# A change to a kernel

A Trainium2 kernel in raw Bass. Each change is traced through the code before it is run; then its result is given, and at the end why.

## The inputs

From the reference program:

~~~python
D_MODEL = 1024
BATCH = 1
SEQ = 512
DEPTH = 1
ROPE_THETA = 500000.0
EPS = 1e-6
Q_BLOCK = 128
A_HEADS = 8
A_KV_HEADS = 2
A_HEAD_DIM = 64
A_ROT_DIM = A_HEAD_DIM // 4
IDX_HEADS = 8
IDX_DIM = 64
IDX_ROT_DIM = IDX_DIM // 4
INDEX_TOPK_MAX = 256
B_HEADS = 8
B_Q_RANK = 256
B_KV_RANK = 128
B_NOPE_DIM = 64
B_ROPE_DIM = 32
B_V_DIM = 64
D_FF = 2816
CONV_WIDTH = 3
A_Q_W = A_HEADS * A_HEAD_DIM
A_KV_W = A_KV_HEADS * A_HEAD_DIM
IDX_Q_W = IDX_HEADS * IDX_DIM
B_OUT_W = B_HEADS * B_V_DIM
IN_SPLITS = [A_Q_W, A_KV_W, A_KV_W, IDX_Q_W, IDX_DIM, IDX_HEADS,
             B_Q_RANK, B_KV_RANK, B_ROPE_DIM, D_MODEL, D_MODEL]
IN_PROJ_W = int(sum(IN_SPLITS))
IN_OFFSETS = [int(o) for o in np.cumsum(IN_SPLITS)[:-1]]
N_META = 16
GRID_W = 64
HEAD_DIM = 64
BLOCK = 128
A_HEADS_2 = 4
NA_ROWS_MAX = 8
NA_COLS = 16
C_HEADS = 8
C_KV_HEADS = 2
WINDOW = 128
T5_BUCKETS = 32
T5_MAX_DIST = 128
N_BRANCH = 3
BRANCH_W = 512
A_COLS = 3 * A_HEADS_2 * 2 * HEAD_DIM
NEG = -1e30
def setup_inputs(seed=0):
    out = dict(first_inputs(seed))
    for name, value in second_inputs(seed + 1).items():
        if name != "x":
            out[name + "_2"] = value
    return out
def setup_inputs(seed=0):
    import zlib
    import numpy as np
    out = dict(_drawn_inputs(seed))
    spreads = {}
    factors = {'norm_mix_g': 3.638,
     'idx_k_norm_g': 4.987,
     'q_a_norm_g': 8.0,
     'kv_a_norm_g': 8.0,
     'norm_ffn_g': 3.201,
     'conv_b': 5.322,
     'lambda_q2_2': 4.402,
     'lambda_k2_2': 8.0,
     'subln_gain_2': 2.935,
     'sink_logits_2': 8.0,
     'norm_ffn2_2': 3.074}
    for name, (base, spread) in spreads.items():
        noise = np.random.default_rng([zlib.crc32(name.encode()), seed]).standard_normal(out[name].shape)
        drawn = base * np.exp(spread * noise) if base else spread * noise
        out[name] = __import__('jax').numpy.asarray(drawn.astype(out[name].dtype))
    for name, factor in factors.items():
        out[name] = (out[name] * factor).astype(out[name].dtype)
    return out
~~~

## The kernel

This version passes the check below. Parts that the changes do not touch are left out, as marked.

~~~python
from contextlib import ExitStack
import math
import numpy as np
import concourse.bass as bass
from concourse import mybir
P = 128
D = 1024
SEQ = 512
META = 16
T = META + SEQ
KT = D // P
D_FF = 2816
F_TILES = D_FF // P
HALF = F_TILES // 2
# ... lines 15 to 19 left out
LINE = 2 * T - 1
# ... lines 21 to 59 left out
    def turn(period, rot, rows, first=0):
# ... lines 61 to 101 left out
SMALL = {"ik": (0, 1, 64, "idx_k_norm_g"), "cq": (1, 2, P, "q_a_norm_g"), "ckv": (3, 1, P, "kv_a_norm_g")}
SMALL_ORDER = ("ik", "cq", "ckv")
def share_tiles(items, numbers, places, apart=(), busy=()):
    tiles = [(n, k) for n in numbers for k in range(items[n][3])]
    at, out = 0, []
    for j in range(places):
        end, mine = (j + 1) * len(tiles) // places, []
# ... lines 109 to 123 left out
def work_of_front():
# ... lines 125 to 128 left out
    def dense(n, first=0, end=None):
# ... lines 130 to 169 left out
    ik, cq0, cq1 = add("ik", "I", 0), add("cq", "I", 0), add("cq", "I", 1)
# ... lines 171 to 231 left out
    at = order.index(("rope", items.index(("aq", "A1", 3, KT))))
# ... lines 233 to 258 left out
    return META + (sum(size for _, size in grid_keys(t)) if name == "B2" else P * len(seen_tiles(t)))
# ... lines 260 to 262 left out
def work_of_mixers():
# ... lines 264 to 330 left out
    for turn, (name, i) in enumerate(TURNS):
# ... lines 332 to 339 left out
        before = BRANCHES[BRANCHES.index(name) - 1] if name != "A2" else None
        for m in {0: (2,), 1: (3, 4), 2: (5,)}.get(turn, (2 * i, 2 * i + 1)):
            if before:
                numbers.append(add("branch", before, m))
# ... lines 344 to 346 left out
        opening = [None, ("vturn", 0), None, ("turn", 0), None, ("pair", 2), None, None]
        sequence = ([] if started else opening) + list(events_of(turn, name))
        started = True
        places = [x for x, e in enumerate(sequence) if e is None]
        busy = [j for j, x in enumerate(places) if x and sequence[x - 1] is not None and sequence[x - 1][0] == "turn"
                and (sequence[x - 1][1] < 16 or sequence[x - 1][1] % 2 == 0)]
        chunks = iter(share_tiles(items, numbers, len(places), WIDE, busy))
        for e in sequence:
            if e is None:
# ... lines 356 to 358 left out
    for m in range(KT):
        n = add("branch", "C2", m)
        dense(n, 0, items[n][3])
    return items, order
PAIRS, VALUES = 48, 80
UNITS = 2 * PAIRS
WIDE = ("k", "v", "kv")
# ... lines 366 to 371 left out
ITEMS, ORDER = work_of_mixers()
EARLY = 3
TURNED = {e: x for x, e in enumerate(e for e in ORDER if e[0] in ("turn", "vturn", "oturn"))}
META_TURNED = {e: x for x, e in enumerate(e for e in ORDER if e[0] == "vturn" or
# ... lines 376 to 396 left out
def grid_place(first, size):
    if size == P:
# ... lines 399 to 405 left out
    return u < 32 and u % 2 == 0
def places_in(u):
    return (0, SEQ) if real_first(u) else (META, 0)
def inverses(u):
    return u // 2 + 1 if u < 32 else u - 15
def outputs_until(v):
# ... lines 412 to 417 stand in the diff
def events(phase):
    kind = phase[0]
    if kind == "front":
        e = items(len(FRONT_ITEMS[0::2]), len(FRONT_ITEMS[1::2]))
        units, ropes = FRONT_VALUES, len(ROPES)
        e.update(s_full=48, scored=units, negm=units, probs=units, rinv=units, o_full=48, o_out=48,
                 o_hi=16, normal=32, pt_full=len(FRONT_TURNED), pt_a=len(FRONT_TURNED), o_low=4, turned=len(SWAPPED), roped=ropes, rope_step=len(SWAPPED),
                 cos_done=ropes, y_done=KT - 1, added=KT - 1, last_added=1, merged_hi=KT, merged_lo=KT, topped=4, x_hi=KT, x_lo=KT, small_sq=4, small_sum=3, small_root=3,
                 small_rstd=3, small_diag=3, small_bcast=3, small_tmp=3, small_hi=3, small_lo=3, key_ready=1, iw_full=1, iw_ready=1, dots_full=16,
                 relu_ready=32, isc_added=32, causal_in=1)
        return 1, e
    if kind == "mixers":
# ... lines 430 to 436 stand in the diff
                 y_done=branches - 1, added=15, last_added=1, merged_hi=KT, merged_lo=KT, bias_ok=32, meta_zero=1)
        e.update(norm_events(KT, True))
        e.update({f"bias_in{r}": bias_landed(max(b for b in range(80) if b % RING == r)) for r in range(RING)})
        return 1, e
    if kind in ("proj_out", "down"):
        e = {**items(1, 1), **({"sq_ready": 2, "sq_added": 2} if sums_squares(phase) else {})}
        if phase in UNSCALED:
            e.update({"xhi_ready": 2, "xn_ready": 2})
        if phase == ("down", 1, 1):
            e.update({"gain_sq_ready": 2, "gain_sq_added": 2})
        if phase == ("down", 3, 1):
            e.update({"plain_ready": 2})
        return 4, e
    if kind == "up":
        e = {**items(1, 1), "hid_hi": 1, "hid_ready": 1, "silu_ready": 1, "hid_ready_f32": 1}
        if phase[1] == 1:
            e.update({"conv_last": 2, "conv_mid": 2, "conv_done": 2})
# ... lines 454 to 470 left out
        self.before, self.turn = {}, 0
# ... lines 472 to 478 left out
    def at(self, event, k):
        return self.turn * self.each.get(event, 0) + (self.before.get(event, 0) + k)
# ... lines 481 to 498 left out
def build(nc, A, out):
    with ExitStack() as ctx:
# ... lines 501 to 505 left out
        xn_hi = sb("xn_hi", [P, KT, T], F32R)
# ... lines 507 to 511 left out
        w_hi = [sb(f"w_hi{s}", [P, HALF, P], F32R) for s in range(2)]
        w_lo = [sb(f"w_lo{s}", [P, HALF, P], F32R) for s in range(2)]
# ... lines 514 to 517 left out
        probs = sb("probs", [P, 2, T])
# ... lines 519 to 586 left out
        mx, negm, rowsum, rinv = small[:, 0:2], small[:, 2:4], small[:, 4:6], small[:, 6:8]
# ... lines 588 to 595 left out
        acc = ctx.enter_context(nc.psum_tensor("acc", [P, 4, 512], F32))
# ... lines 597 to 606 left out
        S = {name: ctx.enter_context(nc.semaphore(name)) for name in EVENTS}
# ... lines 608 to 639 left out
        branch = {"A1": by_rows(A["w_branch_a"]), "B1": by_rows(A["w_branch_b"])}
# ... lines 641 to 648 left out
        def banks(ps, first, blk, rows=slice(0, P)):
# ... lines 650 to 700 left out
        def _(sp):
            n = Tally(sp)
            def load(slot, k, parts):
                sp.wait_ge(fills, 6)
                sp.wait_ge(S[f"split{slot}"], n.at(f"split{slot}", 2 * k - 2))
# ... lines 706 to 752 left out
            def bias_load(b):
# ... lines 754 to 756 left out
                sp.wait_ge(S["scored"], n.at("scored", 2 * pair_of_load(b - RING) + 2 if b >= RING else 0))
# ... lines 758 to 769 left out
            def grid_load(i, hh):
                slot = grid_slot(i, hh)
                if i < 2:
                    sp.wait_ge(S["scored"], n.at("scored", 2 * (12 + slot) + 2))
# ... lines 774 to 780 left out
            for index, ph in enumerate(PHASES):
# ... lines 782 to 787 left out
                elif kind == "front":
# ... lines 789 to 799 left out
                    sp.dma_start(pos_i, spread(A["positions"], SEQ)).then_inc(pos_in, 16)
# ... lines 801 to 864 left out
        def _(pool):
# ... lines 866 to 874 left out
            for index, ph in enumerate(PHASES):
# ... lines 876 to 903 left out
                if ph == ("front",):
                    for what, j, *part in FRONT_ORDER:
                        if what == "rope":
                            x, _, cos, _, rows = rope_of(j)
                            pool.wait_ge(rotary_in, 2)
                            if j == front_item("ik", 0):
                                pool.wait_ge(S["key_ready"], n.at("key_ready", 1))
                            made = roped_item(j)
                            pool.wait_ge(S[f"acc_free{made % 2}"], n.at(f"acc_free{made % 2}", k_of_item(made)))
                            pool.wait_ge(S["roped"], n.at("roped", ROPES[j]))
                            pool.tensor_tensor(rope_x[0:rows, :], x, cos[0:rows, :], ALU.mult).then_inc(S["cos_done"], 1)
                        elif what == "dense" and FRONT_ITEMS[j][0:2] == ("branch", "A1") and FRONT_ITEMS[j][2] < KT - 1:
# ... lines 916 to 923 left out
                if ph == ("mixers",):
                    pool.wait_ge(S["rstd_ready"], n.at("rstd_ready", 1))
                    pool.wait_ge(S["xn_ready"], n.at("xn_ready", KT))
                    for j, x in ((2, qbuf[:, 0, META:T]), (0, gate_of[0]), (1, gate_of[1])):
                        pool.wait_ge(S[f"acc_free{j % 2}"], n.at(f"acc_free{j % 2}", k_of_item(j)))
                        pool.tensor_tensor(x, x, rstd[:, META:T], ALU.mult).then_inc(S["early_scaled"], 1)
                    pool.wait_ge(S["early_scaled"], n.at("early_scaled", EARLY))
# ... lines 931 to 936 left out
                    for what, j, *part in ORDER:
                        if what == "pair" and 16 <= j + 2 < 32:
                            for u in (2 * j + 4, 2 * j + 5):
                                b, (_, i, t, hh) = load_of_unit(u), place_of_unit(u)
                                slot = grid_slot(i, hh)
                                pool.wait_ge(S["scored"], n.at("scored", 2 * pair_of_load(b - RING) + 2))
# ... lines 943 to 945 left out
                                dst = bias_ring[b % RING][:, META:columns_seen("B2", t)]
# ... lines 947 to 950 left out
                        elif (what == "dense" and ITEMS[j][0] == "branch" and part[1] == 4 and ITEMS[j][1] != "A2"
                              and ITEMS[j][1:3] != ("C2", KT - 1)):
                            sums += 1
                            pool.wait_ge(S["y_done"], n.at("y_done", KT + sums))
                            total = merged[:, ITEMS[j][2], META:T]
                            pool.tensor_tensor(total, total, gate_of[ITEMS[j][2]], ALU.add).then_inc(S["added"], 1)
        @block.tensor
        def _(pe):
            n = Tally(pe)
            def item(slot, k, tiles, m, xh, xl, blk, x_ready=None, place=lambda t: t):
                pe.wait_ge(S[f"split{slot}"], n.at(f"split{slot}", 2 * k - 1))
                pe.wait_ge(S[f"acc_free{slot}"], n.at(f"acc_free{slot}", k - 1))
                for t in range(tiles):
                    if t == first_part(tiles):
                        pe.wait_ge(S[f"split{slot}"], n.at(f"split{slot}", 2 * k))
                    if x_ready:
                        pe.wait_ge(S[x_ready], n.at(x_ready, t + 1 - tiles))
                    for w, x in ((w_hi, xh), (w_hi, xl), (w_lo, xh)):
                        for b, (c, size) in enumerate(segs(blk)):
                            mm = pe.matmul(acc[0:m, 2 * slot + b, 0:size], w[slot][:, t, 0:m], x[:, place(t), c:c + size],
                                           start=(t == 0 and w is w_hi and x is xh),
                                           stop=(t == tiles - 1 and w is w_lo))
                mm.then_inc(S[f"item_done{slot}"], 1)
            def bridge(count, bank=sco[:, 0, 0:P]):
                for _ in range(count):
# ... lines 976 to 984 left out
                else:
                    pe.wait_ge(S["sq_added"], n.at("sq_added", 0))
                    pe.matmul(sco[:, 2, :], ones[:, :], square_sum[:, META:T], start=True, stop=True).then_inc(
                        S["sq_used"], 1)
            def front():
                def dense(j, first, end):
# ... lines 991 to 997 stand in the diff
                        if kind == "branch":
                            if name == "B1":
                                pe.wait_ge(S["o_low"], n.at("o_low", 4))
                            else:
# ... lines 1002 to 1018 stand in the diff
                    pe.wait_ge(S[f"acc_free{j % 2}"], n.at(f"acc_free{j % 2}", k_of_item(j)))
                def rope(j):
                    if j not in SWAPPED:
                        return
                    x, matrix, _, _, rows = rope_of(j)
                    if j == front_item("ik", 0):
# ... lines 1025 to 1028 left out
                def score(u):
# ... lines 1030 to 1036 left out
                    else:
                        pe.wait_ge(S["scored"], n.at("scored", u - 1))
                    pe.matmul(sco[:, u % 2, :], qbuf[0:96, head % 2, TILES[t][0]:TILES[t][0] + P],
                              kbuf[0:96, head % 2, META:T], start=True, stop=True).then_inc(S["s_full"], 1)
                def pair(p):
# ... lines 1042 to 1045 left out
                    pe.wait_ge(S["scored"], n.at("scored", 32 + 2 * p))
# ... lines 1047 to 1050 left out
                    mm.then_inc(S["s_full"], 1)
# ... lines 1052 to 1060 left out
                def turn_probs(v):
                    x = FRONT_TURNED["turn", v]
                    if v < 32:
                        pe.wait_ge(S["probs"], n.at("probs", v + 1))
# ... lines 1065 to 1114 left out
                def small_sum(name):
                    first, count, rows, _ = SMALL[name]
# ... lines 1117 to 1123 left out
                    pe.wait_ge(S["small_sq"], n.at("small_sq", first + count))
                    for j in range(4):
                        for k in range(count):
                            mm = pe.matmul(sco[:, 3, j:j + 1], small_square[k][0:rows, P * j:P * j + P], ones[0:rows, 0:1],
                                           start=k == 0, stop=k == count - 1)
# ... lines 1129 to 1147 left out
                def turn_index_weights(j):
                    taken(front_item("ik", 0))
# ... lines 1150 to 1152 left out
                def make_lines():
                    pe.wait_ge(load_in, 16 * TABLE_LOADS)
                    pe.wait_ge(vec_copied, 1)
                    for b in range(3):
                        size = min(352, LINE - 352 * b)
                        mm = pe.matmul(line_banks[b][:, 0:size], table, onehot[:, 352 * b:352 * b + size], start=True,
                                       stop=True)
                    mm.then_inc(lines_full, 1)
                def dots(x):
                    i, j = divmod(x, 4)
                    if x == 0:
                        pe.wait_ge(S["roped"], n.at("roped", score_of_rope("ik")))
# ... lines 1165 to 1170 left out
                    for hh, bank in enumerate(dots_banks(x)):
# ... lines 1172 to 1174 left out
                for what, j, *part in FRONT_ORDER:
                    if what == "dense":
                        dense(j, *part)
# ... lines 1178 to 1195 left out
                    elif what == "pair":
                        pair(j)
# ... lines 1198 to 1203 left out
                    elif what == "vturn":
                        turn_values(j)
                    elif what == "oturn":
                        turn_outputs(j)
            def mixers():
                def dense(j, first, end):
# ... lines 1210 to 1221 stand in the diff
                            else:
# ... lines 1223 to 1243 stand in the diff
                    pe.wait_ge(S["sq_added"], n.at("sq_added", 0))
                    for b, (c, size) in enumerate(segs(2)):
                        mm = pe.matmul(sco[:, 2 + b, 0:size], ones[:, :], square_sum[:, c:c + size], start=True, stop=True)
                    mm.then_inc(S["sq_used"], 1)
                counts = dict(pairs=0, meta=0)
                def scores(pair):
                    name, i, t, _ = place_of_unit(2 * pair)
# ... lines 1251 to 1253 left out
                    if pair == 0:
                        pe.wait_ge(S["root_ready"], n.at("root_ready", 1))
                        pe.wait_ge(S["early_scaled"], n.at("early_scaled", 1))
                    if t == 1:
                        for kind in ("kv" if name == "C2" else "k", "q"):
                            j = ITEMS.index((kind, name, i // 2 * 2 if kind == "kv" else i, KT))
                            pe.wait_ge(S[f"acc_free{j % 2}"], n.at(f"acc_free{j % 2}", k_of_item(j)))
                    pe.wait_ge(S["scored"], n.at("scored", 2 * pair))
                    if name == "C2":
                        seen = seen_tiles(t)
                        size = P * len(seen)
                        parts = ([(0, 0, META + size)] if seen[0] == 1 else
                                 [(META, TILES[seen[0]][0], size), (0, 0, META)])
                        parts = [(hh, 2 * hh, to, c, keys) for to, c, keys in parts for hh in range(2)]
                    elif name == "B2":
                        c, size = META + grid_keys(t)[0][0], columns_seen(name, t)
                        parts = [(0, 0, size)] if t == 1 else [(META, c, size - META), (0, 0, META)]
                        parts = [(hh, 2 * hh, to, c, keys) for to, c, keys in parts for hh in range(2)]
                    else:
                        parts = [(0, 1, 0, 0, META), (0, 0, 0, META, SEQ), (1, 2, 0, META, SEQ), (1, 1, SEQ - META, 0, META)]
                    for x, (hh, bank, to, c, size) in enumerate(parts):
                        r = slice(64 * hh, 64 * hh + 64)
                        if name == "A2" and x == 3:
                            pe.wait_ge(S["meta_scored"], n.at("meta_scored", pair + 1))
                        mm = pe.matmul(sco[:, bank, to:to + size], qbuf[r, i % 2, TILES[t][0]:TILES[t][0] + P],
                                       kbuf[r, keys_at(name, i), c:c + size], start=True, stop=True)
                        if name == "A2" and x == 0:
                            mm.then_inc(S["meta_scored"], 1)
                    mm.then_inc(S["s_full"], 1)
# ... lines 1283 to 1288 left out
                def turn_meta(sources):
                    pe.wait_ge(S["scored"], n.at("scored", 2 * min(counts["pairs"], 16)))
                    pe.wait_ge(S["meta_out"], n.at("meta_out", counts["meta"]))
                    counts["meta"] += 1
                    for k, (src, side) in enumerate(sources):
                        mm = pe.transpose(meta_turned[:, k * P:k * P + side], src, eye[0:side, 0:side])
                    mm.then_inc(S["meta_full"], 1)
                def turn_probs(v):
                    u = unit_of_value(v)
                    name, i, t, hh = place_of_unit(u)
                    if name == "A2":
                        pe.wait_ge(S["mixed"], n.at("mixed", v + 1))
# ... lines 1301 to 1309 left out
                    blocks = {"A2": [(P * b, P) for b in range(4)], "B2": GRID_TURNS[t]}.get(
                        name, [(P * b, P) for b in range(len(seen_tiles(t)))])
                    for b, (at, size) in enumerate(blocks):
                        mm = pe.transpose(turned_of[x % 2][0:size, b * P:(b + 1) * P],
                                          prob_of[u % 4][:, real + at:real + at + size], eye)
# ... lines 1315 to 1339 left out
                def turn_values(turn):
# ... lines 1341 to 1343 left out
                    pe.wait_ge(S[f"acc_free{j % 2}"], n.at(f"acc_free{j % 2}", k_of_item(j)))
# ... lines 1345 to 1383 left out
            def final():
# ... lines 1385 to 1392 left out
                sums(probs[:, 1, :], False).then_inc(S["sq_used"], 1)
                pe.wait_ge(S["plain_ready"], n.at("plain_ready", 0))
                turn_out(right_banks, 4)
            for index, ph in enumerate(PHASES):
# ... lines 1397 to 1422 left out
                elif kind in ("proj_out", "up", "down"):
                    blk = columns_of(ph)
                    tiles, xh, xl = (KT, xn_hi, xn_lo) if kind == "up" else (item_tiles(ph)[0], hid_hi, hid_lo)
# ... lines 1426 to 1446 left out
        def _(act):
            n = Tally(act)
            def split_hi(slot, k, tiles):
                act.wait_ge(S[f"raw_in{slot}"], n.at(f"raw_in{slot}", 32 * k))
                act.wait_ge(S[f"item_done{slot}"], n.at(f"item_done{slot}", k - 1))
                for a, b, parts in split_parts(tiles):
                    act.activation(w_hi[slot][:, a:b, :], raw[slot][:, a:b, :], ACT.Copy).then_inc(
# ... lines 1454 to 1464 left out
            def front(following):
                def take_item(j):
# ... lines 1467 to 1469 left out
                    if kind != "branch":
                        act.wait_ge(S[f"item_done{slot}"], n.at(f"item_done{slot}", k))
# ... lines 1472 to 1490 left out
                    elif kind == "gate":
                        if name == "A1":
                            act.wait_ge(S["scored"], n.at("scored", 32))
# ... lines 1494 to 1502 left out
                def exps(u):
                    act.wait_ge(S["negm"], n.at("negm", u + 1))
                    if u >= 8:
                        act.wait_ge(S["rinv"], n.at("rinv", u - 7))
                    act.activation(front_probs[u % 4], front_probs[u % 4], ACT.Exp, bias=negm4[:, u % 4:u % 4 + 1],
                                   accum_out=rowsum8[:, u % 8:u % 8 + 1]).then_inc(S["probs"], 1)
# ... lines 1509 to 1539 left out
                def first_split(j, part):
                    act.wait_ge(S[f"raw_in{j}"], n.at(f"raw_in{j}", 32))
                    a, b, _ = split_parts(KT)[part]
                    act.activation(w_hi[j][:, a:b, :], raw[j][:, a:b, :], ACT.Copy).then_inc(S[f"hi_ready{j}"], 1)
# ... lines 1544 to 1548 left out
                def square_small(name):
                    first, count, rows, _ = SMALL[name]
                    for k in range(count):
                        item = FRONT_ITEMS.index((name, "I", k, KT))
                        act.wait_ge(S[f"acc_free{item % 2}"], n.at(f"acc_free{item % 2}", k_of_item(item)))
# ... lines 1554 to 1557 left out
                def root_small(name):
                    _, count, rows, _ = SMALL[name]
# ... lines 1560 to 1562 left out
                    act.activation(x_root, sco[:, 3, 0:4], ACT.Sqrt, scale=1.0 / (count * rows), bias=eps).then_inc(
# ... lines 1564 to 1571 left out
                def take_small(name):
                    hi, first, count = (cq_hi, 0, 2) if name == "cq" else (ckv_hi, 2, 1)
# ... lines 1574 to 1588 left out
                def take_dots(x):
                    act.wait_ge(S["dots_full"], n.at("dots_full", x + 1))
                    for hh, bank in enumerate(dots_banks(x)):
# ... lines 1592 to 1596 left out
                for what, j, *part in FRONT_ORDER:
                    if what == "dense" and part[1] == FRONT_ITEMS[j][3]:
                        if later is not None:
                            split_item(later)
                        if FRONT_ITEMS[j][0:2] == ("branch", "A1") and FRONT_ITEMS[j][2] >= 2:
# ... lines 1602 to 1607 left out
                    elif what == "first":
                        first_split(j, *part)
# ... lines 1610 to 1633 left out
                    elif what == "pair":
# ... lines 1635 to 1648 left out
                    if what in ("turn", "vturn", "oturn", "value", "both") and later is not None:
                        split_item(later)
                        later = None
                for k in (KT - 2, KT - 1):
                    merged_hi(1, k, 0)
                split_item(later)
            def mixers(following):
                def take_item(j):
# ... lines 1657 to 1663 stand in the diff
                        first = 1 - slot
# ... lines 1665 to 1670 stand in the diff
                    elif kind == "q":
                        dst, src = qbuf[:, at % 2, META:T], acc[:, slot, :]
                        if name == "B2":
                            dst = dst.rearrange("p (j y c) -> p j y c", j=4, y=NA_ROWS)
                            src = src.rearrange("p (y j c) -> p j y c", j=4, y=NA_ROWS)
                        act.activation(dst, src, ACT.Copy).then_inc(free, 1)
# ... lines 1677 to 1685 stand in the diff
                            act.activation(vT[0:64, c], acc[64:P, b, 0:T // 2], ACT.Copy).then_inc(freed, 1)
                    elif kind == "gate" and j < EARLY:
                        act.activation(gate_of[at], acc[:, slot, :], ACT.Copy).then_inc(free, 1)
                    elif kind == "gate":
                        if name == "B2":
                            act.wait_ge(S["y_done"], n.at("y_done", at + 1))
# ... lines 1692 to 1694 left out
                def split_item(j):
                    tiles = ITEMS[j + 2][3] if j + 2 < len(ITEMS) else following[j % 2]
                    split_hi(j % 2, k_of_item(j) + 1, tiles)
                def exps(u):
                    name, i, t, hh = place_of_unit(u)
                    b, cols = u % 4, slice(0, columns_seen(name, t))
                    act.wait_ge(S["negm"], n.at("negm", u + 1))
                    r = u % 8
                    if u >= 8:
                        ev, k = ("lam_step", (u - 8) // 2 + 1) if u < 40 else ("rinv", inverses(u - 8))
                        act.wait_ge(S[ev], n.at(ev, k))
                    act.activation(prob_of[b][:, cols], prob_of[b][:, cols], ACT.Exp, bias=negm4[:, b:b + 1],
                                   accum_out=rowsum8[:, r:r + 1]).then_inc(S["probs"], 1)
# ... lines 1708 to 1711 left out
                def take_probs(v):
                    name, i, t, hh = place_of_unit(unit_of_value(v))
                    x, seen = TURNED["turn", v], 2 if name == "B2" else columns_seen(name, t) // P
# ... lines 1715 to 1720 left out
                def take_values(turn):
# ... lines 1722 to 1724 left out
                    if turn == 0:
                        act.wait_ge(S["early_scaled"], n.at("early_scaled", EARLY))
# ... lines 1727 to 1762 left out
                def early_gates():
                    act.wait_ge(S["early_scaled"], n.at("early_scaled", EARLY))
# ... lines 1765 to 1818 left out
            for index, ph in enumerate(PHASES):
# ... lines 1820 to 1844 left out
                elif kind == "final":
# ... lines 1846 to 1848 left out
                    for j in range(4):
                        act.wait_ge(out_turned, j + 1)
                        act.activation(x_out[:, j, 0:SEQ], left_banks[j], ACT.Identity, scale=x_rstd[:, j:j + 1]).then_inc(
                            out_copied, 1)
                elif kind in ("proj_out", "down"):
                    blk = columns_of(ph)
                    def turn(i, tiles=own):
                        for s in range(2):
                            if tiles[s]:
                                split_hi(s, 2, tiles[s])
                            if sums_squares(ph):
                                c0 = META if blk == 1 else 0
                                act.wait_ge(S[f"acc_free{s}"], n.at(f"acc_free{s}", 1))
# ... lines 1862 to 1887 left out
                elif kind == "up":
# ... lines 1889 to 1905 left out
                    def turn(i, tiles=own, first=False):
# ... lines 1907 to 1909 left out
                        if ph[1] == 1:
                            for s in range(2):
# ... lines 1912 to 1914 left out
                                act.wait_ge(S[f"acc_free{s}"], n.at(f"acc_free{s}", 1))
# ... lines 1916 to 1932 left out
        def _(dve):
# ... lines 1934 to 1974 left out
            def split_lo(slot, k, tiles):
                done = 2 * k - 2
                for a, b, parts in split_parts(tiles):
                    done += parts
                    dve.wait_ge(S[f"hi_ready{slot}"], n.at(f"hi_ready{slot}", done))
                    dve.tensor_tensor(w_lo[slot][:, a:b, :], raw[slot][:, a:b, :],
                                      w_hi[slot][:, a:b, :].bitcast(F32), ALU.subtract).then_inc(S[f"split{slot}"], parts)
# ... lines 1982 to 1989 left out
            def front(following):
                def take_item(j):
                    kind, name, at, tiles = FRONT_ITEMS[j]
                    slot, k = j % 2, k_of_item(j)
                    if kind == "branch":
                        gate = (gates_b if name == "B1" else gates_a)[at]
                        g = FRONT_ITEMS.index(("gate", name, at, KT))
                        dve.wait_ge(S[f"acc_free{g % 2}"], n.at(f"acc_free{g % 2}", k_of_item(g)))
                        dve.wait_ge(S[f"item_done{slot}"], n.at(f"item_done{slot}", k))
                        dve.scalar_tensor_tensor(out=gate, in0=gate, scalar=1.0, in1=acc[:, slot, :], op0=ALU.add,
                                                 op1=ALU.mult).then_inc(S[f"acc_free{slot}"], 1)
                        if name == "A1" and at == KT - 1:
                            b = FRONT_ITEMS.index(("branch", "B1", at, 4))
                            dve.wait_ge(S[f"acc_free{b % 2}"], n.at(f"acc_free{b % 2}", k_of_item(b)))
                            dve.wait_ge(S[f"acc_free{slot}"], n.at(f"acc_free{slot}", k))
                            last_sum(gate)
                        elif name == "A1":
                            dve.wait_ge(S[f"acc_free{slot}"], n.at(f"acc_free{slot}", k))
# ... lines 2008 to 2025 left out
                def score(u):
                    b, (at, t, hh) = u % 4, front_unit(u)
                    dve.wait_ge(S["s_full"], n.at("s_full", u + 1 if u < 32 else u // 2 + 17))
# ... lines 2029 to 2031 left out
                    dve.tensor_tensor_reduce(out=front_probs[b], in0=sco[:, u % 2, :],
                                             in1=(causal if u < 32 else isc)[t - 1],
                                             scale=96 ** -0.5 if u < 32 else 0.125, scalar=-3e38, op0=ALU.add,
                                             op1=ALU.max, accum_out=mx4[:, b:b + 1]).then_inc(S["scored"], 1)
                    dve.wait_ge(S["scored"], n.at("scored", u + 1))
                    dve.tensor_scalar(negm4[:, b:b + 1], mx4[:, b:b + 1], -1.0, None, ALU.mult).then_inc(S["negm"], 1)
                def invert(v):
                    dve.wait_ge(S["probs"], n.at("probs", v + 1))
# ... lines 2040 to 2053 left out
                def first_split(j, part):
                    dve.wait_ge(S[f"hi_ready{j}"], n.at(f"hi_ready{j}", part + 1))
                    a, b, _ = split_parts(KT)[part]
                    dve.tensor_tensor(w_lo[j][:, a:b, :], raw[j][:, a:b, :], w_hi[j][:, a:b, :].bitcast(F32),
                                      ALU.subtract).then_inc(S[f"split{j}"], 1)
# ... lines 2059 to 2067 left out
                def scale_small(name):
                    _, count, rows, gain = SMALL[name]
# ... lines 2070 to 2074 left out
                    for k in range(count):
# ... lines 2076 to 2079 left out
                        ins.then_inc(S["key_ready" if name == "ik" else "small_tmp"], 1)
                def lower_small(name):
                    hi, lo, first, count = (cq_hi, cq_lo, 0, 2) if name == "cq" else (ckv_hi, ckv_lo, 2, 1)
# ... lines 2083 to 2097 left out
                def take_lines():
                    dve.wait_ge(lines_full, 1)
                    for b in range(3):
                        size = min(352, LINE - 352 * b)
# ... lines 2102 to 2208 left out
            def mixers(following):
                sums = [0]
                def take_item(j):
                    kind, name, at, tiles = ITEMS[j]
                    slot, k = j % 2, k_of_item(j)
                    if kind == "branch":
# ... lines 2215 to 2219 left out
                        dve.wait_ge(S[f"acc_free{g % 2}"], n.at(f"acc_free{g % 2}", k_of_item(g)))
                        dve.wait_ge(S[f"item_done{slot}"], n.at(f"item_done{slot}", k))
                        dve.scalar_tensor_tensor(out=dst, in0=gate_of[at], scalar=1.0, in1=acc[:, slot, :], op0=ALU.add,
                                                 op1=ALU.mult).then_inc(S[f"acc_free{slot}"], 1)
                        dve.wait_ge(S[f"acc_free{slot}"], n.at(f"acc_free{slot}", k))
# ... lines 2225 to 2232 left out
                def score(u):
# ... lines 2234 to 2240 left out
                    dve.wait_ge(S["s_full"], n.at("s_full", u // 2 + 1))
# ... lines 2242 to 2252 left out
                    dve.tensor_tensor_reduce(out=out, in0=added, in1=biases, scale=0.125, scalar=least, op0=ALU.add,
                                             op1=ALU.max, accum_out=mx4[:, b:b + 1]).then_inc(S["scored"], 1)
                    dve.wait_ge(S["scored"], n.at("scored", u + 1))
                    dve.tensor_scalar(negm4[:, b:b + 1], mx4[:, b:b + 1], -1.0, None, ALU.mult).then_inc(S["negm"], 1)
                def mix_maps(pair):
                    b, r = 2 * pair % 4, 2 * pair % 8
                    first, second = prob_of[b], prob_of[b + 1]
                    dve.wait_ge(S["probs"], n.at("probs", 2 * pair + 2))
                    dve.reciprocal(rinv8[:, r:r + 2], rowsum8[:, r:r + 2]).then_inc(S["rinv"], 1)
                    dve.wait_ge(S["rinv"], n.at("rinv", pair + 1))
                    dve.scalar_tensor_tensor(out=rinv8[:, r + 1:r + 2], in0=rowsum8[:, r:r + 1], scalar=neg_lam,
                                             in1=rinv8[:, r + 1:r + 2], op0=ALU.mult, op1=ALU.mult).then_inc(S["lam_step"], 1)
                    dve.wait_ge(S["lam_step"], n.at("lam_step", pair + 1))
# ... lines 2266 to 2269 left out
                    last.then_inc(S["mixed"], 1)
# ... lines 2271 to 2288 left out
                def normalize(u):
                    name, i, t, hh = place_of_unit(u)
                    r, x = u % 8, prob_of[u % 4][:, 0:columns_seen(name, t)]
                    dve.wait_ge(S["probs"], n.at("probs", u + 1))
# ... lines 2293 to 2408 left out
            for index, ph in enumerate(PHASES):
# ... lines 2410 to 2436 left out
                elif kind in ("proj_out", "down"):
                    blk = columns_of(ph)
                    factor = 0.5 if ph != ("down", 1, ph[2] if kind == "down" else 0) else 1.0
                    def turn(i, tiles=own):
                        for s in range(2):
                            dve.wait_ge(S[f"item_done{s}"], n.at(f"item_done{s}", 1))
                            x = span(one(h[:, bass.ds(i * 2 + s, 1), :]), blk)
                            dve.scalar_tensor_tensor(out=x, in0=banks(acc, 2 * s, blk), scalar=factor, in1=x,
                                                     op0=ALU.mult, op1=ALU.add).then_inc(S[f"acc_free{s}"], 1)
# ... lines 2446 to 2468 left out
                elif kind == "up":
# ... lines 2470 to 2483 left out
                    def scale(s):
                        dve.wait_ge(S[f"item_done{s}"], n.at(f"item_done{s}", 1))
# ... lines 2486 to 2550 left out
    arrays.update(c_square=square, c_onehot=onehot, c_band=band)
    nope, first, second = np.split(arrays["w_uq"], [64, 80], axis=-1)
# ... lines 2553 to 2559 left out
~~~

## The check

Each version is built for the chip and then run in the instruction-level simulator with its race detector on. The run must end, and the outputs must be finite and agree with the reference within bounds. A version can fail by a data race, a semaphore race, a deadlock, NaN or inf, wrong values, a read of memory that it has not written, or a refusal by the build. The simulator fills memory that was never written with NaN and refuses most reads of bytes that still belong to an earlier tile. The race detector takes semaphore waits and drains, with what follows from them, as order. Queue order serves between TensorE's matmuls and transposes, except in the row-tile case below; on another engine it does not order a compute instruction's write after an earlier compute instruction's read, whatever the distance. It also counts as data races, when nothing orders them, two engines on one PSUM bank and 32-partition quadrant, reads included; two matmuls from different row tiles of one tiling mode into one bank and quadrant; and two Pool instructions in which different Q7 cores both read or both write the same 16 partitions, the cores being counted from each operand's start partition. A wait on an engine's compute instruction covers its earlier compute instructions. Most reads of SBUF or PSUM bytes last written under another tensor's name are refused, padding included.

## Change 1, to the kernel above

~~~diff
--- before.py
+++ after.py
@@ -412,6 +412,19 @@
     return v + 1 if v < 16 else 16 + (v - 16) // 2 + 1
 def first_part(tiles):
     return tiles // 2 if tiles >= 4 else tiles
+def products(first, end, tiles, slot, wide):
+    lead, tail = min(end, 2), max(first, tiles - 2 if wide else tiles)
+    out = []
+    if first < lead:
+        for b in (slot, 1 - slot) if wide else (slot,):
+            for parts in ((0, 1), (2,)):
+                out += [(t, b, part) for t in range(first, lead) for part in parts]
+    for t in range(max(first, lead), max(tail, lead)):
+        if t < end:
+            out += [(t, b, part) for part in range(3) for b in ((0, 1) if wide else (slot,))]
+    for b in (1 - slot, slot) if wide else ():
+        out += [(t, b, part) for t in range(max(tail, lead), end) for part in range(3)]
+    return out
 def split_parts(tiles):
     half = first_part(tiles)
     return [(0, half, 1), (half, tiles, 1)] if half < tiles else [(0, tiles, 2)]
@@ -430,7 +443,7 @@
         e = items(len(ITEMS[0::2]), len(ITEMS[1::2]))
         count = {name: sum(x[0] == name for x in ORDER) for name in ("pair", "turn", "value", "vturn", "oturn")}
         gates, branches = (sum(x[0] == kind for x in ITEMS) for kind in ("gate", "branch"))
-        e.update(s_full=count["pair"], meta_scored=16, half_free=sum(x[0] in WIDE for x in ITEMS), scored=UNITS, negm=UNITS, probs=UNITS, lam_step=16, mixed=16,
+        e.update(s_full=count["pair"], meta_scored=16, half_free=sum(x[0] in WIDE for x in ITEMS), half_done=sum(x[0] in WIDE for x in ITEMS), scored=UNITS, negm=UNITS, probs=UNITS, lam_step=16, mixed=16,
                  pt_full=len(TURNED), pt_a=len(TURNED), meta_full=len(META_TURNED),
                  meta_out=len(META_TURNED), o_low=4, o_full=48, rinv=16 + 64, o_out=48, o_hi=32, normal=64,
                  early_used=KT - 1, early_scaled=EARLY, early_gate=2, sink_exp=32, sink_sum=32, squares_in=4, o_root=4, o_rstd=4, o_scaled=4, gate_ready=gates,
@@ -991,7 +1004,7 @@
                     kind, name, at, tiles = FRONT_ITEMS[j]
                     slot, k = j % 2, k_of_item(j)
                     if first == 0:
-                        pe.wait_ge(S[f"split{slot}"], n.at(f"split{slot}", 2 * k - 1))
+                        pe.wait_ge(S[f"hi_ready{slot}"], n.at(f"hi_ready{slot}", 2 * k - 1 if first_part(tiles) < tiles else 2 * k))
                         pe.wait_ge(S[f"acc_free{slot}"], n.at(f"acc_free{slot}", k - 1))
                         if kind == "bq" and at == 0 or kind == "bkv" and at == 0:
                             pe.wait_ge(S["small_lo"], n.at("small_lo", 2 if kind == "bq" else 3))
@@ -1002,17 +1015,18 @@
                                 pe.wait_ge(S["o_out"], n.at("o_out", 48))
                     xh, xl = {"bq": (cq_hi, cq_lo), "bkv": (ckv_hi, ckv_lo)}.get(
                         kind, outputs[name] if kind == "branch" else (xn_hi, xn_lo))
-                    for t in range(first, end):
-                        if kind == "ik":
+                    for t, b, part in products(first, end, tiles, slot, False):
+                        w, x = ((w_hi, xh), (w_hi, xl), (w_lo, xh))[part]
+                        if kind == "ik" and part == 0:
                             if t == 0:
                                 pe.wait_ge(x_copied_act, 2)
                             pe.wait_ge(S["x_lo"], n.at("x_lo", t + 1))
-                        if t == first_part(tiles):
+                        if t == 0 and part == 2:
+                            pe.wait_ge(S[f"split{slot}"], n.at(f"split{slot}", 2 * k - 1 if first_part(tiles) < tiles else 2 * k))
+                        if t == first_part(tiles) and part == 0:
                             pe.wait_ge(S[f"split{slot}"], n.at(f"split{slot}", 2 * k))
-                        for w, x in ((w_hi, xh), (w_hi, xl), (w_lo, xh)):
-                            mm = pe.matmul(acc[:, slot, 0:SEQ], w[slot][:, t, :], x[:, t, META:T],
-                                           start=(t == 0 and w is w_hi and x is xh),
-                                           stop=(t == tiles - 1 and w is w_lo))
+                        mm = pe.matmul(acc[:, b, 0:SEQ], w[slot][:, t, :], x[:, t, META:T],
+                                       start=(t == 0 and part == 0), stop=(t == tiles - 1 and part == 2))
                     if end == tiles:
                         mm.then_inc(S[f"item_done{slot}"], 1)
                 def taken(j):
@@ -1210,12 +1224,10 @@
                     kind, name, at, tiles = ITEMS[j]
                     slot, k, wide = j % 2, k_of_item(j), kind in WIDE
                     if first == 0:
-                        pe.wait_ge(S[f"split{slot}"], n.at(f"split{slot}", 2 * k - 1))
+                        pe.wait_ge(S[f"hi_ready{slot}"], n.at(f"hi_ready{slot}", 2 * k - 1))
                         pe.wait_ge(S[f"acc_free{slot}"], n.at(f"acc_free{slot}", k - 1))
-                        if j > 0 and ITEMS[j - 1][0] in WIDE and not wide:
+                        if j > 0 and ITEMS[j - 1][0] in WIDE:
                             pe.wait_ge(S["half_free"], n.at("half_free", sum(x[0] in WIDE for x in ITEMS[:j])))
-                        elif wide and j > 0:
-                            pe.wait_ge(S[f"acc_free{1 - slot}"], n.at(f"acc_free{1 - slot}", (j + 1) // 2))
                         if kind == "branch":
                             if name == "A2":
                                 pe.wait_ge(S["o_low"], n.at("o_low", 4))
@@ -1223,21 +1235,26 @@
                                 pe.wait_ge(S["o_out"], n.at("o_out", 32 if name == "B2" else 48))
                     xh, xl = outputs[name] if kind == "branch" else (xn_hi, xn_lo)
                     parts = [(0, META + SEQ // 2), (META + SEQ // 2, SEQ // 2)] if wide and name == "B2" else segs(2 if wide else 1)
-                    for t in range(first, end):
-                        if t == first_part(tiles):
+                    for t, b, part in products(first, end, tiles, slot, wide):
+                        w, x = ((w_hi, xh), (w_hi, xl), (w_lo, xh))[part]
+                        c, size = parts[b if wide else 0]
+                        to = META if wide and name == "B2" and b == 1 else 0
+                        if t == 0 and part == 0 and b != slot:
+                            pe.wait_ge(S[f"acc_free{1 - slot}"], n.at(f"acc_free{1 - slot}", (j + 1) // 2))
+                        if t == 0 and part == 2 and b == slot:
+                            pe.wait_ge(S[f"split{slot}"], n.at(f"split{slot}", 2 * k - 1))
+                        if t == first_part(tiles) and part == 0:
                             pe.wait_ge(S[f"split{slot}"], n.at(f"split{slot}", 2 * k))
-                        if j == 0:
+                        if j == 0 and part == 0:
                             pe.wait_ge(S["xn_ready"], n.at("xn_ready", t + 1 - KT))
-                        elif j == EARLY:
+                        elif j == EARLY and part == 0 and b == slot:
                             pe.wait_ge(S["xn_ready"], n.at("xn_ready", t + 1))
-                        for w, x in ((w_hi, xh), (w_hi, xl), (w_lo, xh)):
-                            for b, (c, size) in enumerate(parts):
-                                to = META if wide and name == "B2" and b == 1 else 0
-                                mm = pe.matmul(acc[:, b if wide else slot, to:to + size], w[slot][:, t, :], x[:, t, c:c + size],
-                                               start=(t == 0 and w is w_hi and x is xh),
-                                               stop=(t == tiles - 1 and w is w_lo))
-                        if j == EARLY - 1 and t < tiles - 1:
+                        mm = pe.matmul(acc[:, b, to:to + size], w[slot][:, t, :], x[:, t, c:c + size],
+                                       start=(t == 0 and part == 0), stop=(t == tiles - 1 and part == 2))
+                        if j == EARLY - 1 and t < tiles - 1 and part == 2:
                             mm.then_inc(S["early_used"], 1)
+                        if wide and t == tiles - 1 and part == 2 and b != slot:
+                            mm.then_inc(S["half_done"], 1)
                     if end == tiles:
                         mm.then_inc(S[f"item_done{slot}"], 1)
                 def sum_squares():
@@ -1657,7 +1674,9 @@
                     kind, name, at, tiles = ITEMS[j]
                     slot, k = j % 2, k_of_item(j)
                     free = S[f"acc_free{slot}"]
-                    if kind != "branch":
+                    if kind in WIDE:
+                        act.wait_ge(S["half_done"], n.at("half_done", sum(x[0] in WIDE for x in ITEMS[:j + 1])))
+                    elif kind != "branch":
                         act.wait_ge(S[f"item_done{slot}"], n.at(f"item_done{slot}", k))
                     if kind in ("k", "v") and name == "B2":
                         dst = kbuf[:, at % 2, :] if kind == "k" else vT[:, :]
@@ -1665,6 +1684,7 @@
                         if first == 0:
                             act.activation(dst[:, 0:META], acc[:, 0, 0:META], ACT.Copy)
                         act.activation(by_columns(dst, first), grid_bank(first), ACT.Copy).then_inc(S["half_free"], 1)
+                        act.wait_ge(S[f"item_done{slot}"], n.at(f"item_done{slot}", k))
                         if first == 1:
                             act.activation(dst[:, 0:META], acc[:, 0, 0:META], ACT.Copy)
                         act.activation(by_columns(dst, 1 - first), grid_bank(1 - first), ACT.Copy).then_inc(free, 1)
@@ -1677,9 +1697,13 @@
                     elif kind in ("k", "v"):
                         dst = kbuf[:, at % 2, :] if kind == "k" else vT[:, :]
                         for b, freed in ((1 - slot, S["half_free"]), (slot, free)):
+                            if b == slot:
+                                act.wait_ge(S[f"item_done{slot}"], n.at(f"item_done{slot}", k))
                             act.activation(dst[:, T // 2 * b:T // 2 * (b + 1)], acc[:, b, 0:T // 2], ACT.Copy).then_inc(freed, 1)
                     elif kind == "kv":
                         for b, freed in ((1 - slot, S["half_free"]), (slot, free)):
+                            if b == slot:
+                                act.wait_ge(S[f"item_done{slot}"], n.at(f"item_done{slot}", k))
                             c = slice(T // 2 * b, T // 2 * (b + 1))
                             for half in range(2):
                                 act.activation(kbuf[64 * half:64 * half + 64, at // 2, c], acc[0:64, b, 0:T // 2], ACT.Copy)
~~~

### Trace

Step 1. The hunks in order.
- `products(first, end, tiles, slot, wide)`: new host helper that lists (tile, bank, part) triples.
- `events("mixers")`: adds `half_done`, counted once per WIDE item.
- front `dense`: the first wait moves from `split{slot}` to `hi_ready{slot}`; the loop runs over `products`, with a `split` wait before the first `w_lo` product.
- mixers `dense`: the same move; the `half_free` wait now covers wide items too; the `acc_free{1 - slot}` wait moves inside the loop; `half_done` is incremented on the last product of bank 1-slot.
- ACT mixers `take_item`: WIDE items wait `half_done`, then `item_done` before the second half (B2 k/v, other k/v, kv).

Step 2. `products`, narrow, tiles 8, first 0, end 8, slot 0. lead = 2, tail = max(0, 8) = 8. The first loop, for parts (0,1): t0p0, t0p1, t1p0, t1p1; then parts (2,): t0p2, t1p2. The middle covers t = 2..7 with three parts each. The last loop is over `()`. Every (t, part) comes once. The last triple is (7, slot, 2), so `mm` with `end == tiles` is the stop product. For pieces first 2, end 4: lead = 2, `first < lead` is false, the middle is range(2, 8) filtered by t < 4. For first 1, end 3: lead 2, t1 then t2. For first 0, end 1: lead 1, then range(max(0,1), 8) filtered by t < 1 gives none. All complete.

Step 3. `products`, wide, tiles 8, first 0, end 8, slot 0: tail = 6. Lead: bank 0 t0p0, t0p1, t1p0, t1p1, t0p2, t1p2; then bank 1 likewise. Middle t = 2..5: each part on banks 0, 1. Tail: bank 1 t6, t7 with three parts, then bank 0 t6, t7. For a piece first 4, end 8: lead = 2, tail = max(4,6) = 6; middle range(4,6), tail range(6,8). For a piece first 6, end 8: tail 6, middle empty. For a piece first 7, end 8: tail 7, range(7,8) on both banks. For first 0, end 4: tail 6, middle range(2,6) filtered to 2,3, last loop range(6,4) empty. Every product appears once. `mm` ends on bank `slot`, t7, part 2.

Step 4. Accumulation flags. `start=(t == 0 and part == 0)` is the first product on each bank: bank slot begins with t0p0, and bank 1-slot too. The Trainium skill's PSUM page says that the first matmul clears the bits over its bank and quadrants, and later ones accumulate. One `start` exists per bank here. For B2 with b == 1, `to = META` and size 256 in bank 1; for b == 0, size is META + 256 at 0. Bank 1 has its own start. `stop` falls on t7p2 in each bank, the last of that bank. The sum is only reordered.

Step 5. Does `hi_ready` allow `w_hi` to be read for t0, t1? ACT `split_hi` writes a:b and increments `hi_ready`; the amount is on lines left out, but `split_lo` waits `hi_ready` at `done = 2k-2 + parts`, so hi_ready counts as split does: 2k-1 after the first half, 2k after the second. For tiles 8, `first_part` is 4, so 2k-1 covers tiles 0..3. For tiles below 4, `split_parts` returns one part worth 2, and the front uses 2k there. In the front's `first_split`, `hi_ready` increments by 1 and the wait is `part + 1`, agreeing with k = 1.

The mixers wait at `2 * k - 1` always. With one part worth 2, reaching 2k-1 means reaching 2k, since 2 arrives at once. For tiles 4 (branch), first_part 2: parts (0,2) and (2,4). The lead is tiles 0 and 1, covered by 2k-1.

Step 6. Front with tiles 1 or 2 (bq has tiles 2, bkv 1). tiles 2: first_part = 2, so t == first_part never happens, and the split wait at t == 0, part == 2 uses 2k. Lead = min(2,2): t0p0, t0p1, t1p0, t1p1, t0p2, t1p2. The wait precedes t0p2, so `w_lo` of both tiles is ready. tiles 1: lead = min(1,2) = 1: t0p0, t0p1, then t0p2 after the wait. For tiles 4: lead 0, 1 use split 2k-1, t2 part 0 waits split 2k before any of tile 2's parts.

Step 7. Removing the earlier split wait: `raw` and `w_hi` rewriting. DVE `split_lo` reads `w_hi`; ACT rewrites `w_hi` after `item_done` k-1. Did ACT's next `split_hi` get DVE's read of `w_hi` ordered through `item_done`? PE still waits split 2k before the item's last products, so `item_done` k still follows both DVE parts. DVE writes `w_lo` after `hi_ready`, itself after ACT's `item_done` k-1 wait; that covers earlier reads of `w_lo`. Unchanged.

Step 8. Is the `hi_ready` wait racy as a semaphore? One engine, ACT, increments it, in the printed lines (`split_hi`, `first_split`). A wait 2k-1 is met by ACT's increment number alone. The increments at 2k+1 need `item_done` k, so the count cannot run past. Does any reset of semaphores matter, such as loops using `turn`? `front` and `mixers` are one-turn phases and `n.at` uses `before`; `hi_ready` is in `items(...)` as DVE already calls `n.at("hi_ready…")`. PE's Tally is built from the same events. DVE already calls that name, so it exists.

Step 9. Data visible to PE beyond `w_hi`: did the split wait bring other orders transitively? In the front, PE reads `xn_hi`/`xn_lo` of the normalised x. `ik` waits `x_copied_act` and `x_lo` per tile. `split` came from DVE, and a wait on an engine's compute instruction covers its earlier compute instructions. For later items, the tiles `xn_lo` were waited for by `ik` up to KT on the same PE queue; PE is in order. If `ik` is item 0, all later kinds follow. In the ik lead p0 waits x_lo t+1 before p1 of the same tile. p2 of t0 follows both. Fine. If `x_hi` is written by ACT, `x_lo` from DVE subtracts it and so follows.

For bq, `small_lo` is waited at first == 0. For branch, `o_low` for B1 and `o_out` 48 for A1 are waited, before the loop. A1's `outputs` at o_out 48 may have been split into hi and lo by ACT and DVE; if `o_out` is the last event of both, fine. `outputs[name]` are written on lines left out, and which engine increments `o_out` is not printed. Could `split` from DVE have covered the lo half? The named wait is explicitly the guard for A1, and `o_out` counts to 48 as outputs; `o_hi` is 16 and `o_low` 4. The deciding lines are left out.

Step 10. Mixers, `acc_free`. For a narrow item j after a wide one: PE waits `acc_free{slot}` k-1 and `half_free`. Wide j: `acc_free{slot}` at k-1 is item j-2; bank 1-slot was last used by item j-1, waited inside the loop at t0p0 of b != slot by `acc_free{1 - slot}` at (j+1)//2. For j = 3, slot 1: 1-slot = 0, items 0, 2 counted: (3+1)//2 = 2. Right. For j = 4, slot 0: odd items 1, 3: 5//2 = 2. Right.

With j-1 wide: item j's bank slot is the 1-slot bank of item j-1, freed by `half_free`; count sum(WIDE in ITEMS[:j]) includes j-1. Item j-1's own slot is freed by `acc_free`. For wide j this is now waited up front. If j-1 is narrow but j-2 is wide, then j-2's halves: own slot under `acc_free{slot}` k-1; its other bank was waited for by j-1. Good. The inner wait sits in the lead, which always runs in the piece with first == 0; t == 0, part == 0, b != slot happens once there. For j = 0 wide: would wait `acc_free1` at (1)//2 = 0, harmless. EARLY = 3 items are q, gate, gate by Pool's `(2, qbuf…), (0, gate…), (1, gate…)`.

Step 11. Deadlock question: PE now starts bank slot of wide j while ACT still evacuates j-1. ACT takes j-1 after `item_done` of j-1, already issued. No cycle: ACT's `take_item(j)` waits `half_done`, given by PE in the tail, which needs `split{slot}` 2k by DVE and `hi_ready` 2k by ACT, both issued before. ACT's order of split_item relative to take_item is unaltered.

Step 12. `half_done` placement: `wide and t == tiles - 1 and part == 2 and b != slot` fires on (7, 1-slot, 2), once per wide item. Matmuls complete in program order, per the Trainium skill's TensorE page, and this is the last product on that bank. ACT then reads bank 1-slot while PE works on bank slot: separate banks. The wait value sum over ITEMS[:j+1] is the ordinal of j. Count in `events` matches. The semaphore is made by `S = {name … for name in EVENTS}`; EVENTS is on lines left out. Were it a collected set from `events(phase)`, it exists; the other names in the dict are handled likewise, and the semaphore count is a limit whose total cannot be formed here.

Step 13. B2 k/v on ACT: `first = 1 - slot`. If first == 0 (slot 1): META copy from bank 0, then grid_bank(0), then wait item_done, then grid_bank(1). If first == 1 (slot 0): grid_bank(1) first, wait item_done, then META from bank 0 and grid_bank(0). Bank 0 holds META + 256, in both cases read after its completion. `half_free` lands on bank 1-slot's last read. The META read in slot 1 precedes the grid copy on ACT, so it is covered.

Step 14. Other k/v and kv: b = 1-slot first after `half_done`, then `item_done` at b == slot. Does WIDE contain every kind reaching those arms? `WIDE = ("k","v","kv")`, and all such items take the `half_done` wait. Items of kind `v` for B2 or A2, yes.

ACT previously waited `item_done` before writing `kbuf`/`vT`; now it writes half earlier. Who reads the old `kbuf[:, at % 2]` or `vT`? PE reads `kbuf` in `scores` and `vT` in `turn_values`. ACT writing after `half_done` is ordered after PE instructions before the tail of item j. Between the half_done matmul and the item_done matmul only dense products of bank slot, t6 and t7, lie if both come in one piece. If t6 and t7 were in separate pieces (7,8 alone), the tail is only t7; then bank 1-slot t7p2 and slot t7 are still in the same last piece. The middle piece ending at 7 (t6) is earlier. So no `scores` or `turn_values` falls between half_done and item_done, as both are in the same call. ACT's write keeps the same order against PE's earlier reads.

Step 15. `xn_ready` in the mixers: j == 0 with part 0 waits t + 1 - KT; lead is t0p0, t0p1, t1p0. Each tile's p0 precedes its p1 and p2. j == EARLY, wide or not: waits on b == slot, part 0. In the lead, slot goes first. In the middle for slot 1, order is part 0: b = 0 then b = 1. So with slot = j % 2 = 3 % 2 = 1 and a wide item 3, t2p0 on b = 0 is issued before the wait on b == 1. The wait for tile t arrives one product late. Then for t = 2..5 bank 0's part 0 reads `xn_hi[:, t]` before `xn_ready` t + 1. In the tail, b = 1-slot = 0 comes first: t6, t7 on bank 0 with all three parts, reading `xn_hi` and `xn_lo`, before the waits on bank 1.

Step 16. Is item EARLY wide? Items 0, 1, 2 are gate, gate, q (Pool scales slots `gate_of[0]`, `gate_of[1]`, `qbuf`). `opening` has `("vturn", 0)`, `("turn", 0)`, then `("pair", 2)`, so early k and v are needed; ITEMS' building lines are left out. `turn_values` waits `acc_free` of some j, and only q has come among the first three, so pair 0 needs k next. The item 3 is thus k (or v), wide for A2 in all likelihood. Item 2 narrow reads only xn META:T and a wide one reads all T.

Step 17. What does `xn_ready` order at EARLY? The early items use unscaled x (`early_scaled` multiplies by rstd afterwards), and `early_used`, on item 2 per tile t < 7, tells the writer that tile t has been used and may be rewritten with the scaled x. So tile t is rewritten between item 2 and item 3. PE reads tile 2 on bank 0 ahead of `xn_ready` 3; the last wait was `xn_ready` 2 at t1. Bank 0's read of `xn_hi[:, 2, …]` is not ordered by its `xn_ready` wait with the write of tile 2. Bank 0's t6 and t7 products are likewise issued with only `xn_ready` 6 behind them. Could another wait cover it? `split1` 2k at t4 is DVE's: whether DVE's split of item 3 falls after its scaling writes is on lines left out. `hi_ready1`, `acc_free0` at t0 come from item 2's taking, before or around scaling. For t2 the previous wait is `split1` 2k-1 on t0p2. A DVE split issued after all xn writes would cover, but then the per-tile wait would be idle. That depends on hidden order, yet the tile-wise waits show PE is meant to run alongside the writes.

Step 18. Weighing. Everything else closes: banks, half_done, acc_free, split waits. The open fault is the guard `elif j == EARLY and part == 0 and b == slot`, with slot 1 and middle order (0, 1), tail order (1 - slot, slot): bank 0 reads tiles 2..7 of `xn_hi`, and tiles 6 and 7 of `xn_lo`, ahead of their `xn_ready` wait. The race detector would see a write and a read of xn unordered; wrong values would come only if timing bites. The forecast is a data race, with the remaining doubt on whether hidden DVE order covers the reads.

Verdict before the run: it fails with a data race (chance of passing: 14 in 100).

### Result

The version failed with a data race.

~~~text
RaceCondition: Single-core race (core 0)
READ(xn_hi) without proper synchronization with prior op WRITE(xn_hi) which is Activation instruction #919, but this READ is only synchronized with Activation instructions through #918.
Prior Instruction I-12412 : ACT Activation wait:S[early_used]>=5 out=[dt.float32r@xn_hi_set+2112:[[4224, 128], [1, 528]]] in=[dt.float32@pt_set:[[1280, 128], [1, 528]], 0, 1, 0] func=ActivationFunctionType.Copy  update:S[xhi_ready]++1
Current Instruction I-6156 :  PE Matmult wait:S[split1]>=194 out=[dt.float32@acc_set:[[2048, 128], [1, 264]]] in=[dt.float32r@xn_hi_set+2112:[[4224, 128], [1, 264]], dt.float32r@w_hi1_set+512:[[1408, 128], [1, 128]]] start_tensor_calc=False stop_tensor_calc=False tile_size=(128, 128) tile_position=(0, 0) 
~~~

## Trying a fix

Steps 15 to 18 found this fault: the PE Matmult under `split1` 194 reads tile 4 (2112 = 4 * 528) for a 264-column half, and ACT #919, which waits `early_used` 5, writes it. The repair needs `xn_ready` before each tile's first product on either bank.

~~~diff
--- before.py
+++ after.py
@@ -1248,5 +1248,5 @@
                         if j == 0 and part == 0:
                             pe.wait_ge(S["xn_ready"], n.at("xn_ready", t + 1 - KT))
-                        elif j == EARLY and part == 0 and b == slot:
+                        elif j == EARLY and part == 0:
                             pe.wait_ge(S["xn_ready"], n.at("xn_ready", t + 1))
                         mm = pe.matmul(acc[:, b, to:to + size], w[slot][:, t, :], x[:, t, c:c + size],
~~~

Part 0 leads each tile on each bank, so with the bank test gone, tiles 2 to 7 wait `xn_ready` t + 1 whichever bank comes first. The second wait per tile asks for a count already reached and adds no dependency. The writers' last release is `item_done` of item 2, issued earlier, so no cycle shows. The remaining risk is a fault hidden behind this one, in `half_done` or in operands that the former `split` wait covered. Chance of passing: 82 in 100.

The patched version passed the check.

The run confirms that removing `b == slot` clears the reported race and that no other fault stopped the check; the patched version was not run on a chip. This cures the fault. The repeated wait per tile asks for a count already reached, so no further order and no part of the change is lost. The forecast's "The writers' last release is `item_done` of item 2" guesses at left-out lines. The `j == 0` guard has no bank test and needs no mending.

## Why change 1 failed

The deciding rule is in the check: the race detector takes semaphore waits and drains, with what follows from them, as order, so the wait that covers a write has to precede the first read on either bank. Before the change, the `xn_ready` wait stood once per tile, ahead of both banks.

The Trainium skill's architecture page says that engines run independently and that unsynchronized access to the same memory is a real hazard, so a chip could multiply a stale or half-written tile (not run).

The trace in hindsight. The forecast was right, and by the real cause, found in steps 15 and 17; the patched version bears it out.

False in step 17: "For t2 the previous wait is `split1` 2k-1 on t0p2". The bank 0 lead comes after that and waits `acc_free0` at (3 + 1) // 2 = 2. Step 17 also has `hi_ready1` come "from item 2's taking"; by the printed `split_item`, item 3's weights are split by `split_item(1)`, after `item_done1` of item 1.

Two side remarks are also loose. In step 10, "For wide j this is now waited up front" holds for `half_free` alone; the `acc_free` that frees item j-1's own slot is waited inside the loop. In step 11, "ACT takes j-1 after `item_done` of j-1" is false where item j-1 is wide, since ACT then starts at `half_done`. Neither bears on the race.

Steps 17 and 18 extend the race to tiles 2..7; the message proves tile 4 only, and whether other waits cover tiles 2 and 3 is not shown.

Step 16's wide item 3 was a likelihood resting on left-out lines; the message's 264-column product confirms it. The doubt over a hidden DVE order is settled for tile 4: `split1` did not cover the write. Steps 5, 9 and 12 also leaned on left-out lines.

To carry over. When a loop over banks is reordered and a per-tile wait is tied to one bank, list the order in which the banks first touch each tile, in the lead, middle and tail and for each slot, and check that the wait precedes the first reader.
